# A change to a kernel

A Trainium2 kernel in Tile. Each change is traced through the code before it is run; then its result is given, and at the end why.

## The inputs

From the reference program:

~~~python
D_MODEL = 1024
BATCH = 1
SEQ = 256
DEPTH = 2
CHUNK = 64
HEAD_DIM = 64
EPS = 1e-6
ATTN_HEADS = 8
ATTN_WIDTH = ATTN_HEADS * HEAD_DIM
LEFT_CHUNKS = 8
BAND_CHUNKS = LEFT_CHUNKS + 1
BAND_LEN = BAND_CHUNKS * CHUNK
MAX_REL = 128
REL_TABLE = MAX_REL + CHUNK
SSM_WIDTH = D_MODEL // 4
SSM_GROUP = 16
SSM_GROUPS = SSM_WIDTH // SSM_GROUP
SSM_STATE = 64
DT_MIN = 1e-3
DT_MAX = 1e-1
RET_HEADS = 4
RET_WIDTH = RET_HEADS * HEAD_DIM
ROPE_BASE = 10000.0
MIX_WIDTH = ATTN_WIDTH + SSM_WIDTH + RET_WIDTH
IN_WIDTH = 3 * ATTN_WIDTH + SSM_WIDTH + 4 * RET_WIDTH
N_GROUPS = 4
EXPERTS_PER_GROUP = 8
N_EXPERTS = N_GROUPS * EXPERTS_PER_GROUP
TOP_K = 2
EXPERT_FF = 256
kernel_name = "hybrid_streaming_encoder_hmoe"
~~~

The reference program's inputs, by name, type and shape:

~~~text
x: float32 [1, 256, 1024]
c: float32 [1, 1024]
norm1_g: float32 [2, 1024]
norm2_g: float32 [2, 1024]
w_ada: float32 [2, 1024, 6144]
b_ada: float32 [2, 6144]
w_in: float32 [2, 1024, 2816]
attn_rel_bias: float32 [2, 8, 192]
ssm_a_re: float32 [2, 16, 64]
ssm_a_im: float32 [2, 16, 64]
ssm_log_dt: float32 [2, 16]
ssm_b_re: float32 [2, 16, 64, 16]
ssm_b_im: float32 [2, 16, 64, 16]
ssm_c_re: float32 [2, 16, 16, 64]
ssm_c_im: float32 [2, 16, 16, 64]
ssm_d: float32 [2, 256]
ssm_w_glu: float32 [2, 256, 256]
ssm_b_glu: float32 [2, 256]
ret_gn_g: float32 [2, 256]
w_out: float32 [2, 1024, 1024]
moe_w_group: float32 [2, 1024, 4]
moe_b_group: float32 [2, 4]
moe_w_expert: float32 [2, 1024, 32]
moe_b_expert: float32 [2, 32]
moe_w_gate: float32 [2, 32, 1024, 256]
moe_w_up: float32 [2, 32, 1024, 256]
moe_w_down: float32 [2, 32, 256, 1024]
final_g: float32 [1024]
~~~

## The kernel

This version passes the check below. Parts that the changes do not touch are left out, as marked.

~~~python
import collections
import contextlib
import numpy as np
import concourse.bacc as bacc
import concourse.bass as bass
import concourse.tile as tile
from concourse import mybir
from concourse.bass_utils import run_bass_kernel_spmd
F32 = mybir.dt.float32
F32R = mybir.dt.float32r
BF16 = mybir.dt.bfloat16
I32 = mybir.dt.int32
AF = mybir.ActivationFunctionType
ALU = mybir.AluOpType
AX = mybir.AxisListType
L = 2
S = 256
D = 1024
NE = 32
# ... lines 20 to 31 stand in the diff
        out[n] = (o, o + w)
        o += w
    return out, o
PAR, NPAR = _cols([("bglu", 2), ("dskip", 2), ("gng", 2), ("bre", 256), ("bim", 256), ("cre", 256), ("cim", 256),
                   ("wglu", 512)])
PRB, NPRB = _cols([("rb", 40), ("wr", 320)])
CST, NCST = _cols([("c", 8), ("g1n", 16), ("g2n", 16), ("bada", 96), ("are", 16), ("aim", 16), ("ldt", 16),
                   ("ident", 128), ("tri", 128), ("iota", 64), ("d8", 8), ("cos", 64), ("sin", 64),
                   ("decay", 16), ("fg", 8)])
def body(tc, I, O):
    nc = tc.nc
    V, G, A, PE, SP = nc.vector, nc.gpsimd, nc.scalar, nc.tensor, nc.sync
    with tc.tile_pool(name="cp", bufs=1) as cp, tc.tile_pool(name="ring", bufs=NW) as ring, \
            tc.tile_pool(name="pp", bufs=2, space=bass.MemoryType.PSUM) as pp:
        cnt = [0]
        def nm(s):
            cnt[0] += 1
# ... lines 49 to 55 stand in the diff
        @contextlib.contextmanager
        def phase(name):
            with tc.tile_pool(name=nm(name), bufs=1, reuse_waits="tile") as a, \
                    tc.tile_pool(name=nm(name), bufs=1, reuse_waits="tile") as b:
                now[:] = name, a, b
                yield
        def sb(shape, tag, dt=F32):
            name, a, b = now
            return (a if tag in FIRST[name] else b).tile(shape, dt, name=nm(tag), tag=tag, bufs=BUFS[name].get(tag, 1))
        def tagged(tag):
            return lambda shape, dt=F32: sb(shape, tag, dt)
        b4, b2, y2, b1_ = (tagged(t) for t in ("b4", "b2", "y2", "b1"))
        def big(dt=F32):
            return sb([128, 2048], "big", dt)
# ... lines 70 to 73 left out
        def wload(src, t=None):
            if t is None:
                t = ring.tile([128, 2048], F32, name=nm("w"), tag="w")
            SP.dma_start(t, src)
# ... lines 78 to 81 left out
        def load_win(l, i):
            return ahead.pop((l, i), None) or wload(I["win"][l, i])
# ... lines 84 to 89 left out
        def wslot():
            i = turn[0] % (NW + NW2 + NW3)
            turn[0] += 1
            if i < NW2:
                return sb([128, 2048], "ring2")
            if i < NW2 + NW:
                return ring.tile([128, 2048], F32, name=nm("w"), tag="w")
            return sb([128, 2048], "ring3")
        def load_gu(l, e, h):
            t = wslot()
            src = I["wgu"][l, e, h] if isinstance(e, int) else I["wgu"][l, bass.ds(e, 1), h].rearrange("o p n -> (o p) n")
            SP.dma_start(t, src)
            return t.rearrange("p (k n) -> p k n", k=4)
        def load_wd(l, e):
            t = wslot().rearrange("p (f n) -> p f n", f=2)
            src = I["moe_w_down"][l, e] if isinstance(e, int) else \
                I["moe_w_down"][l, bass.ds(e, 1)].rearrange("o r n -> (o r) n")
            SP.dma_start(t, src.rearrange("(f p) n -> p f n", p=128))
            return t.rearrange("p f (h n) -> p f h n", h=2)
        def part_gu(l, e, k):
            t = y2([128, 512])
# ... lines 111 to 113 left out
        def part_wd(l, e, f, h):
            t = y2([128, 512])
# ... lines 116 to 130 left out
        def C(n):
            return cst[:, CST[n][0]:CST[n][1]]
# ... lines 133 to 139 left out
        ident = C("ident")
# ... lines 141 to 145 left out
        V.tensor_copy(tri_bf, C("tri"))
        th = cp.tile([128, 8], F32, name="cth")
        A.activation(th, C("c"), AF.Tanh, scale=0.5)
        c1 = cp.tile([128, 8], F32, name="cc1")
        V.scalar_tensor_tensor(c1, th, 1.0, C("c"), op0=ALU.add, op1=ALU.mult)
        V.tensor_scalar(c1, c1, 0.5, None, op0=ALU.mult)
        modT = [cp.tile([128, 48], F32, name=f"modT{l}") for l in range(L)]
        def ada_mm(acc, k, w):
            for t in range(4):
                PE.matmul(acc[32 * t:32 * t + 32, :], c1[:, k:k + 1].to_broadcast([128, 32]), w[:, t * 512:(t + 1) * 512],
# ... lines 156 to 162 left out
        def ada_slot(l, j):
# ... lines 164 to 169 left out
            w = ahead.pop((l, "ada", j), None) or load_ada(l, g, k)
# ... lines 171 to 173 left out
        def ada_row(acc):
            row = y2([128, 512])
# ... lines 176 to 178 left out
        def ada_gate(l, g, acc):
            row = y2([128, 512])
            V.tensor_tensor(row, acc, bias_row.pop((l, g)), op=ALU.add)
            gr = gates[l, g] = b4([128, 1024]) if g == 1 else cp.tile([128, 1024], F32, name=nm("gr2"), tag="gr2")
            for h in range(2):
                o = 32 * (2 * g - 2 + h)
                A.dma_start(gr[:, h * 512:(h + 1) * 512], row[o:o + 32, :].unsqueeze(1).to_broadcast([32, 4, 512]))
            return row
        def ada_biased(l, g, row):
            tp = ps("tr")
# ... lines 189 to 193 left out
            tp = ps("tr")
# ... lines 195 to 201 left out
        def along(v, dst, h):
            p = ps("tr")
            for f in range(4):
                col = v[:, h * 4 + f:h * 4 + f + 1]
                PE.matmul(p[:, f * 128:(f + 1) * 128], col.to_broadcast([128, 128]), ident, start=True, stop=True)
            A.activation(dst[:, h * 512:(h + 1) * 512], p, AF.Copy)
# ... lines 208 to 217 left out
        def mean_square(ss):
            v = sb([128, 2], "ssv")
            V.tensor_tensor(v, ss[:, :, 0], ss[:, :, 1], op=ALU.add)
            V.tensor_scalar(v, v, 1.0 / D, EPS, op0=ALU.mult, op1=ALU.add)
# ... lines 222 to 228 left out
        def rms(dst, eng):
            r = rms_scale(dst[:, 0, 0:512])
            V.tensor_scalar(dst[:, 0], x[:, 0], r[:, 0:1], None, op0=ALU.mult)
            if eng is A:
                A.activation(dst[:, 1], x[:, 1], AF.Copy, scale=r[:, 1:2])
            else:
                V.tensor_scalar(dst[:, 1], x[:, 1], r[:, 1:2], None, op0=ALU.mult)
        def round_(dst, src, scale):
            MAGIC = 12582912.0
            V.tensor_scalar(dst, src, scale, MAGIC, op0=ALU.mult, op1=ALU.add)
            V.tensor_scalar(dst, dst, -MAGIC, None, op0=ALU.add)
        LN2H, LN2L = 0.693359375, -2.12194440e-4
        COEF = [1.0 / 5040, 1.0 / 720, 1.0 / 120, 1.0 / 24, 1.0 / 6, 0.5, 1.0]
        def expm1(src, w, tag):
            xx = sb([128, w], tag + "x")
            V.tensor_scalar(xx, src, -87.3, 88.0, op0=ALU.max, op1=ALU.min)
# ... lines 245 to 272 left out
        def mod2pi(dst, src, n):
            round_(n, src, 1.0 / TWO_PI)
            V.scalar_tensor_tensor(dst, n, -C1, src, op0=ALU.mult, op1=ALU.add)
            V.scalar_tensor_tensor(dst, n, -C2, dst, op0=ALU.mult, op1=ALU.add)
            V.scalar_tensor_tensor(dst, n, -C3, dst, op0=ALU.mult, op1=ALU.add)
            V.tensor_scalar(dst, dst, PI, -PI, op0=ALU.min, op1=ALU.max)
        def sincos(sn, cs, ang, half, neg=False):
            A.activation(sn, ang, AF.Sin, scale=(-1.0 if neg else 1.0))
            A.activation(half, ang, AF.Sin, scale=0.5)
            V.tensor_tensor(half, half, half, op=ALU.mult)
            V.tensor_scalar(cs, half, -2.0, 1.0, op0=ALU.mult, op1=ALU.add)
# ... lines 284 to 290 left out
        def s5_prep():
            ldt = C("ldt")
            _, dt = expm1(ldt, 16, "e1")
            live = sb([128, 16], "live")
            V.tensor_scalar(live, ldt, -87.3, None, op0=ALU.is_ge)
            V.tensor_tensor(dt, dt, live, op=ALU.mult)
            zr = sb([128, 16], "zr")
            V.tensor_tensor(zr, C("are"), dt, op=ALU.mult)
            phi = sb([128, 16], "phi")
            V.tensor_tensor(phi, C("aim"), dt, op=ALU.mult)
# ... lines 301 to 316 left out
            V.tensor_tensor(m2, C("are"), C("are"), op=ALU.mult)
            V.tensor_tensor(t, C("aim"), C("aim"), op=ALU.mult)
# ... lines 319 to 321 left out
            V.tensor_tensor(t, nr, C("are"), op=ALU.mult)
            V.tensor_tensor(t2, ni, C("aim"), op=ALU.mult)
            V.tensor_tensor(t, t, t2, op=ALU.add)
            V.tensor_tensor(co_re, t, m2, op=ALU.mult)
            V.tensor_tensor(t, ni, C("are"), op=ALU.mult)
            V.tensor_tensor(t2, nr, C("aim"), op=ALU.mult)
# ... lines 328 to 333 left out
            V.tensor_scalar(t16, C("iota")[:, 0:16], -1.0, None, op0=ALU.add)
            t16 = t16[:, None, :].to_broadcast([128, 16, 16])
            for src, tc_, ts_ in ((ph, fine_c, fine_s), (ph16, crs_c, crs_s)):
                ang = b1_([128, 16, 16])
                red = b1_([128, 16, 16])
                nn = b1_([128, 16, 16])
                V.tensor_tensor(ang, src.unsqueeze(2).to_broadcast([128, 16, 16]), t16, op=ALU.mult)
                mod2pi(red, ang, nn)
                sincos(ts_, tc_, red, nn, neg=True)
        def s5_layer_prep(l):
# ... lines 344 to 346 left out
            cr = co_re[:, l * 8:(l + 1) * 8].unsqueeze(2).to_broadcast([128, 8, 32])
            ci = co_im[:, l * 8:(l + 1) * 8].unsqueeze(2).to_broadcast([128, 8, 32])
            for q in range(2):
                b1 = b1_([128, 8, 32])
                b2 = b1_([128, 8, 32])
                V.tensor_tensor(b1, bre, (cr, ci)[q], op=ALU.mult)
                V.tensor_tensor(b2, bim, (ci, cr)[q], op=ALU.mult)
                V.tensor_tensor(b1, b1, b2, op=(ALU.subtract, ALU.add)[q])
                z = sb([128, 2, 128], "bT")
                p = ps("tr")
                b1f = b1.rearrange("p t c -> p (t c)")
# ... lines 358 to 360 left out
                bt.append(z)
            ncim = b1_([128, 256])
# ... lines 363 to 365 left out
            hg = sb([128, 2], "hgn")
            V.tensor_scalar(hg, Pm(l, "gng"), 0.5, None, op0=ALU.mult)
            return bt, ncim, hb, hg
        def s5(l, prep, uT, yT):
            E_, z_, end = {}, {}, {}
            def tables(st):
                q = l * 8 + st
                E = E_[st] = b2([128, 2, 256])
                t1 = b1_([128, 16, 16])
                t2 = b1_([128, 16, 16])
                fc = fine_c[:, q, None, :].to_broadcast([128, 16, 16])
                fs = fine_s[:, q, None, :].to_broadcast([128, 16, 16])
                gc = crs_c[:, q, :].unsqueeze(2).to_broadcast([128, 16, 16])
                gs = crs_s[:, q, :].unsqueeze(2).to_broadcast([128, 16, 16])
# ... lines 380 to 387 left out
            def inner(st0):
                bus = [ps("sc").rearrange("p (h s) -> p h s", h=2) for _ in range(2)]
# ... lines 390 to 396 left out
            def scan(st, bu):
                q = l * 8 + st
                E = E_.pop(st)
                m1 = b2([128, 2, 256])
                m2 = b2([128, 2, 256])
                V.tensor_tensor(m1, bu, E[:, 0, None, :].to_broadcast([128, 2, 256]), op=ALU.mult)
                V.tensor_tensor(m2, bu, E[:, 1, None, :].to_broadcast([128, 2, 256]), op=ALU.mult)
# ... lines 404 to 406 left out
                r = radius[:, q:q + 1].to_broadcast([128, 256])
                for c in range(2):
                    V.tensor_tensor_scan(w[:, c], r, m1[:, c], 0.0, ALU.mult, ALU.add)
                z1 = b2([128, 2, 256])
                z2 = m1
                V.tensor_tensor(z1, w, E[:, 0, None, :].to_broadcast([128, 2, 256]), op=ALU.mult)
                V.tensor_tensor(z2, w, E[:, 1, None, :].to_broadcast([128, 2, 256]), op=ALU.mult)
# ... lines 414 to 427 left out
            def finish():
                v = b2([128, 2, 256])
# ... lines 430 to 432 left out
                t = b2([128, 2, 256])
# ... lines 434 to 455 left out
        def attention(l, qT, kT, v, bias, yT):
            s_, p_ = {}, {}
            def scores(hp):
                scs = [ps("sc") for _ in range(2)]
                for a, b, q0, k1 in ((0, 256, 128, 256), (256, 384, 0, 128)):
                    for j, sc in enumerate(scs):
                        o = slice(64 * j, 64 * j + 64)
# ... lines 463 to 466 left out
            def softmax(h, sc):
                s = s_[h] = y2([128, 512])
# ... lines 469 to 479 left out
            def turn(h):
                s = s_.pop(h)
                tp = ps("tr")
# ... lines 483 to 485 left out
                pT = p_[h] = y2([128, 512])
                A.activation(pT[:, 0:384], tp[:, 0:384], AF.Copy)
            def mix(hp):
                op = ps("ac")
                pT = [p_.pop(2 * hp + j) for j in range(2)]
                for t in range(2):
                    for j in range(2):
                        o, hc = 64 * j, slice((2 * hp + j) * 64, (2 * hp + j) * 64 + 64)
                        q, k = ((slice(0, 256), slice(0, 256)), (slice(128, 256), slice(256, 384)))[t]
# ... lines 495 to 499 left out
        def retention(prep, qkr, vgr, yT):
            cos = C("cos").rearrange("p (t f) -> p t f", t=2)
            sin = C("sin").rearrange("p (t f) -> p t f", t=2)
            T_ = {}
            def start():
                T_["q"], T_["k"] = (y2([128, 2, 256]) for _ in range(2))
                T_["s"] = [y2([128, 512])[:, 0:384] for _ in range(4)]
            def rope(t):
                a = T_["a", t] = y2([128, 16, 32])
                b = y2([128, 8, 2, 32])
                qv = qkr[:, t].rearrange("p (h f) -> p h f", f=32)
                qv2 = qkr[:, t].rearrange("p (h j f) -> p h j f", j=2, f=32)
                sb8 = sin[:, t, None, :].to_broadcast([128, 8, 32])
                V.tensor_tensor(a, qv, cos[:, t, None, :].to_broadcast([128, 16, 32]), op=ALU.mult)
# ... lines 514 to 518 left out
            def turn(t):
                af = T_.pop(("a", t)).rearrange("p h f -> p (h f)")
                tp = ps("tr")
                for c in range(4):
                    PE.transpose(tp[:, c * 128:(c + 1) * 128], af[:, c * 128:(c + 1) * 128], ident)
                tk = slice(t * 128, (t + 1) * 128)
                for i, n in enumerate("qk"):
                    A.activation(T_[n][:, :, tk], tp[:, i * 256:(i + 1) * 256].rearrange("p (c s) -> p c s", c=2), AF.Copy)
            def scores(c):
                scs = [ps("sc") for _ in range(2)]
                kTr, qTr = T_["k"], T_["q"]
                for a, b, k0, q0 in ((0, 256, 0, 0), (256, 384, 128, 128)):
                    for j, sc in enumerate(scs):
                        o = slice(64 * j, 64 * j + 64)
                        PE.matmul(sc[:, a:b], kTr[o, c, k0:k0 + 128], qTr[o, c, q0:256], start=True, stop=True,
                                  tile_position=(64 * j, 0))
                for j, sc in enumerate(scs):
                    s = T_["s"][2 * c + j]
                    d = [C("decay")[:, t * 8 + 4 + 2 * c + j:][:, 0:1] for t in range(2)]
                    for t in range(2):
                        q = slice(256 * t, 256 * t + 128)
                        V.scalar_tensor_tensor(s[:, q], sc[:, q], d[t], C("tri"), op0=ALU.mult, op1=ALU.mult)
                    A.activation(s[:, 128:256], sc[:, 128:256], AF.Copy, scale=d[0])
            def mix(t):
                sT = T_["s"]
                yp = ps("tr")
                for h in range(4):
                    ye, vc = yp[:, h * 64:(h + 1) * 64], slice(h * 64, (h + 1) * 64)
                    PE.matmul(ye, sT[h][:, t * 128:(t + 1) * 128], vgr[:, 0, vc], start=True, stop=(t == 0))
                    if t:
                        PE.matmul(ye, sT[h][:, 256:384], vgr[:, 1, vc], start=False, stop=True)
                y = b1_([128, 4, 64])
                V.tensor_tensor(y, yp[:, 0:256].rearrange("p (h e) -> p h e", h=4),
                                C("decay")[:, t * 8:t * 8 + 4].unsqueeze(2).to_broadcast([128, 4, 64]), op=ALU.mult)
                mu = sb([128, 4], "rmu")
                V.tensor_reduce(mu, y, axis=AX.X, op=ALU.add)
                V.tensor_scalar(mu, mu, 1.0 / 64, None, op0=ALU.mult)
                V.tensor_tensor(y, y, mu.unsqueeze(2).to_broadcast([128, 4, 64]), op=ALU.subtract)
                sq = b1_([128, 4, 64])
                V.tensor_tensor(sq, y, y, op=ALU.mult)
                var = sb([128, 4], "rvar")
                V.tensor_reduce(var, sq, axis=AX.X, op=ALU.add)
                V.tensor_scalar(var, var, 1.0 / 64, EPS, op0=ALU.mult, op1=ALU.add)
                r = rsqrt(var, 4, "rv")
                V.tensor_tensor(y, y, r.unsqueeze(2).to_broadcast([128, 4, 64]), op=ALU.mult)
                tg = T_["g", t] = b1_([128, 256])
# ... lines 565 to 568 left out
            def out(t):
                tg = T_.pop(("g", t))
                tp = ps("tr")
                for c in range(2):
                    PE.transpose(tp[:, c * 128:(c + 1) * 128], tg[:, c * 128:(c + 1) * 128], ident)
                tk = slice(t * 128, (t + 1) * 128)
# ... lines 575 to 590 left out
        def product(a, get_w, ks, turned, evac, step, banks=None, last=True):
            pt = banks or [ps("mm") for _ in range(2)]
            n = len(ks)
            whs = {}
            def half(i, t):
                k = ks[i]
                first, end = banks is None and i == 0, last and i == n - 1
                if turned:
                    for f in range(2):
                        fs = slice((2 * t + f) * 128, (2 * t + f + 1) * 128)
# ... lines 601 to 603 left out
                else:
                    ts_ = slice(t * 128, (t + 1) * 128)
# ... lines 606 to 610 left out
            for i in range(n):
                whs[i] = split_w(get_w(ks[i]))
                half(i, 0)
                if not last or i < n - 3:
                    half(i, 1)
                elif i == n - 1:
                    done(0)
                    for j in range(n - 3, n):
                        half(j, 1)
# ... lines 620 to 622 left out
        def mixing(l, pre, xn, r4):
            todo = collections.defaultdict(list)
            def at(g, f, *args):
                todo[g].append((f, args))
            def run(g):
                for f, args in todo.pop(g, ()):
                    f(*args)
            with tc.manual_schedule(engines={mybir.EngineType.PE}):
# ... lines 631 to 637 left out
                yT = [big(F32R).rearrange("p (c s) -> p c s", c=8) for _ in range(2)]
# ... lines 639 to 645 left out
                h2 = [early(F32R).rearrange("p (c s) -> p c s", c=8) for _ in range(2)]
                sh, a = mod(l, 0), sb([128, 8], "acol")
                V.scalar_tensor_tensor(a, mod(l, 1), 1.0, Pm(l, "g1n"), op0=ALU.add, op1=ALU.mult)
                for c in range(0, 8, 2):
                    p = ps("tr").rearrange("p (c s) -> p c s", c=2)
# ... lines 651 to 653 left out
                    h = y2([128, 2, 256])
# ... lines 655 to 663 left out
                for k2 in range(4):
                    for k in (0, 1):
                        for f in range(2):
                            fs = slice(k * 256 + f * 128, k * 256 + (f + 1) * 128)
# ... lines 668 to 706 left out
                qT = b4([128, 4, 256])
                kT = b4([128, 4, 256])
                v = b4([128, 2, 512])
                att = {}
                def attend():
                    bias = [sb([128, 1024], "r4").rearrange("p (h k) -> p h k", h=4) for _ in range(2)]
# ... lines 713 to 721 left out
                def to_token(dst):
                    return lambda t, p: A.activation(dst[:, t], p, AF.Copy)
# ... lines 724 to 739 left out
                def out_chunk(k):
                    bank[:] = product(yT, out_w(0), [k], False, None, lambda i: None, banks=list(bank) or None, last=False)
                fill = [(out_chunk, (k,)) for k in (6, 7, 4, 5)]
                def next_fill():
                    if fill:
                        f, args = fill.pop(0)
# ... lines 746 to 755 left out
                def to_x(h):
                    hs = slice(h * 512, (h + 1) * 512)
                    def evac(t, p):
                        tmp = y2([128, 512])
                        V.tensor_tensor(tmp, p, gr1[:, hs], op=ALU.mult)
                        V.tensor_tensor(x[:, t, hs], x[:, t, hs], tmp, op=ALU.add)
# ... lines 762 to 765 left out
                squares.append(ss)
                scr = y2([128, 512])
# ... lines 768 to 772 left out
        def route_prep(l):
# ... lines 774 to 776 left out
            V.scalar_tensor_tensor(a2, mod(l, 4), 1.0, Pm(l, "g2n"), op0=ALU.add, op1=ALU.mult)
            p = ps("tr")
            for k in range(8):
                PE.matmul(p[0:40, 0:1], wr[:, k, :], sh2[:, k:k + 1], start=(k == 0), stop=(k == 7))
            lc = cp.tile([40, 1], F32, name=nm("lc"), tag="lc")
            A.activation(lc, p[0:40, 0:1], AF.Copy)
            V.tensor_tensor(wr, wr, a2.unsqueeze(2).to_broadcast([128, 8, 40]), op=ALU.mult)
            rbs[l] = lc
        def route_bias(l):
            p = ps("tr")
            PE.matmul(p[:, 0:40], rbs[l].to_broadcast([40, 128]), ident[0:40, 0:40], start=True, stop=True)
            V.tensor_tensor(Pm(l, "rb"), Pm(l, "rb"), p[:, 0:40], op=ALU.add)
        def route(l, filler, scaled):
            wr = Pm(l, "wr").rearrange("p (k n) -> p k n", k=8)
# ... lines 791 to 797 stand in the diff
                return p
            def logits(h, t):
                for c in range(4):
                    PE.matmul(pl[:, t * 40:(t + 1) * 40], xT[h, t][:, c * 128:(c + 1) * 128], wr[:, 4 * h + c, :],
                              start=(h + c + t == 0), stop=(h == 1 and c == 3), skip_group_check=True)
            ss = squares.pop()
            scr = y2([128, 512])
            row_squares(ss, 1, 0, scr)
            for h, t in ((0, 0), (0, 1), (1, 0)):
                p = turned(h, t)
                A.activation(xT[h, t], p, AF.Copy)
            logits(0, 0)
            p = turned(1, 1)
            logits(0, 1)
            filler(1)
            scr = y2([128, 512])
# ... lines 814 to 816 left out
            V.tensor_copy(xT[1, 1], p)
# ... lines 818 to 825 left out
            filler(5)
            def flat(a):
                return a.rearrange("p n e -> p (n e)")
            def wide(a):
                return a.unsqueeze(2).to_broadcast([128, 10, 8])
            def first_max(src, tag):
                m = sb([128, 10], tag + "m")
                V.tensor_reduce(m, src, axis=AX.X, op=ALU.max)
                at_ = sb([128, 10, 8], tag + "a")
                V.tensor_tensor(at_, src, wide(m), op=ALU.is_equal)
                V.tensor_tensor(at_, at_, C("d8")[:, None, :].to_broadcast([128, 10, 8]), op=ALU.mult)
                f = sb([128, 10], tag + "f")
                V.tensor_reduce(f, at_, axis=AX.X, op=ALU.max)
# ... lines 839 to 845 stand in the diff
            m2, at2, f2 = first_max(ev2, "b")
            def experts_of(a, w):
                return a.rearrange("p (t g) e -> p t g e", t=2)[:, :, 0:4, 0:w]
            o4 = oh1.rearrange("p (t g) e -> p t g e", t=2)[:, :, 4, 0:4].unsqueeze(3).to_broadcast([128, 2, 4, 8])
            at3 = sb([128, 10, 8], "at3")
            V.scalar_tensor_tensor(flat(at3), flat(oh1), 8.0, flat(at2), op0=ALU.mult, op1=ALU.max)
            V.tensor_tensor(experts_of(at3, 8), experts_of(at3, 8), o4, op=ALU.mult)
            mb = sb([128, 2, 32], "mb", dt=BF16)
            V.tensor_tensor(mb.rearrange("p t (g e) -> p t g e", g=4), experts_of(at3, 8),
                            experts_of(f2.unsqueeze(2), 1).to_broadcast([128, 2, 4, 8]), op=ALU.is_ge)
            pq = ps("tr")
            PE.matmul(pq[:, 0:32], tri_bf, mb[:, 0], start=True, stop=True)
            PE.matmul(pq[:, 32:64], ones_bf, mb[:, 0], start=True, stop=False)
            PE.matmul(pq[:, 32:64], tri_bf, mb[:, 1], start=False, stop=True)
            posm = sb([128, 2, 32], "posm")
            V.tensor_tensor(posm, pq[:, 0:64].rearrange("p (t e) -> p t e", t=2), mb, op=ALU.mult)
            cmi = sb([128, 1], "cmi", dt=I32)
# ... lines 863 to 868 stand in the diff
                V.tensor_tensor(ge, lg[:, :, 32:36], m5[:, :, 4:5].to_broadcast([128, 2, 4]), op=ALU.subtract)
                e = sb([128, 2, 5], "ee")
                V.tensor_tensor(e.rearrange("p t g -> p (t g)"), m2, m1, op=ALU.subtract)
                A.activation(ge, ge, AF.Exp)
                A.activation(e, e, AF.Exp)
                gs = sb([128, 2], "gs")
                V.tensor_reduce(gs, ge, axis=AX.X, op=ALU.add)
                w1 = sb([128, 2, 5], "w1")
                V.tensor_scalar(w1, e, 1.0, None, op0=ALU.add)
                V.tensor_tensor(w1, w1, gs.unsqueeze(2).to_broadcast([128, 2, 5]), op=ALU.mult)
# ... lines 879 to 885 stand in the diff
                V.tensor_tensor(flat(both), flat(both), flat(wa), op=ALU.add)
                V.tensor_tensor(comb.rearrange("p t (g e) -> p t g e", g=4), experts_of(both, 8), o4, op=ALU.mult)
            def order():
                pc = ps("ac")
                PE.matmul(pc[:, 0:32], ones_bf, mb[:, 0], start=True, stop=False)
                PE.matmul(pc[:, 0:32], ones_bf, mb[:, 1], start=False, stop=True)
                cnt = sb([128, 32], "cnt")
                V.tensor_copy(cnt, pc[:, 0:32])
# ... lines 894 to 909 stand in the diff
                V.tensor_copy(numi, num)
                posd, comd = sb([128, 2, DYN], "posd"), sb([128, 2, DYN], "comd")
                for t in range(2):
                    sorted_(posd[:, t], posm[:, t, FIX:NE])
                for t in range(2):
                    sorted_(comd[:, t], comb[:, t, FIX:NE])
                V.memset(less, 0.0)
                V.tensor_scalar(less[:, FIX:NE], rank, HEAVY + 0.5, float(CAP - LIGHT), op0=ALU.is_gt, op1=ALU.mult)
                V.tensor_tensor(cnt, cnt, less, op=ALU.add)
                cm = sb([128, 1], "cm")
                V.tensor_reduce(cm, cnt, axis=AX.X, op=ALU.max)
                V.tensor_copy(cmi, cm)
                return numi, posd, comd
            less = sb([128, 32], "less")
            return posm, comb, cmi, r, weights, order, less
        def matrix(D_, at, pos, w):
            n = pos.shape[2]
            for t in range(2):
                V.tensor_tensor(D_[:, t, at:at + n * w].rearrange("p (e s) -> p e s", s=w),
                                C("iota")[:, None, 0:w].to_broadcast([128, n, w]),
                                pos[:, t].unsqueeze(2).to_broadcast([128, n, w]), op=ALU.is_equal)
        def experts(posm, comb, xhi, xlo, a2, sh2, gr2, l, ahead=True, D0=None, between=None, order=None, more=True,
                    late=None):
            hg, Dm = {}, {}
            rounds = []
            if ahead:
                numi, posd, comd = order
                _, num = nc.values_load_multi_w_load_instructions(
                    numi[0:1, :], engines=(mybir.EngineType.SP,), min_val=FIX, max_val=NE - 1,
                    skip_runtime_bounds_check_because="sums of a permutation's 0/1 rows times FIX..NE-1")
                at_ = {"fixed": 0, "heavy": FIX, "light": FIX + HEAVY}
# ... lines 941 to 957 stand in the diff
                gathered(blk, slice(0, rounds[last[blk]][1] + 128), 1)
            def gathered(blk, ss, n):
                pc = {}
                w = ss.stop - ss.start
                for c0 in range(0, 8, n):
                    for i in range(0, 4, 2):
                        for c in range(c0, c0 + n):
                            if i == 0:
                                pc[c] = ps(("tr", "ac")[c // 2 % 2])[:, 0:w]
                            cs = slice(c * 128, (c + 1) * 128)
                            for t in range(2):
                                PE.matmul(pc[c], (xlo if i else xhi)[:, t, cs], Dm[blk][:, t, ss],
# ... lines 970 to 976 stand in the diff
                        else:
                            V.tensor_scalar(h, pc[c], a2[:, c:c + 1], sh2[:, c:c + 1], op0=ALU.mult, op1=ALU.add)
            def slots(r):
                blk, po, w, _, cmb, es = rounds[r]
                Dc = b1_([128, 2, 128])
                for t in range(2):
                    G.tensor_tensor(Dc[:, t].rearrange("p (e s) -> p e s", s=w),
                                    Dm[blk][:, t, po:po + 128].bitcast(F32).rearrange("p (e s) -> p e s", s=w),
                                    cmb[:, t].unsqueeze(2).to_broadcast([128, len(es), w]), op=ALU.mult)
                tp = ps("tr")
                for t in range(2):
# ... lines 988 to 1006 stand in the diff
                    PE.matmul(gu[o:o + w, :], hg[blk, k][:, po + o:po + o + w],
                              ws[k // 4][j][:, k % 4] if ahead else part_gu(l, es[j], k),
                              start=(k == 0), stop=(k == 7), tile_position=(0, o))
                si = b1_([128, 256])
                A.activation(si, gu[:, 0:256], AF.Silu)
                act = b1_([128, 256])
                V.scalar_tensor_tensor(act, gu[:, 256:512], cw, si, op0=ALU.mult, op1=ALU.mult)
                return act
            def turned(act):
                tq = ps("mm")
                for f in range(2):
                    PE.transpose(tq[:, f * 128:(f + 1) * 128], act[:, f * 128:(f + 1) * 128], ident)
                aT = b1_([128, 256])
                A.activation(aT, tq[:, 0:256], AF.Copy)
                return aT
            def down(r, aT):
# ... lines 1023 to 1029 stand in the diff
                    PE.matmul(yp[h][o:o + w, :], aT[:, f * 128 + o:f * 128 + o + w],
                              wd[j][:, f, h] if ahead else part_wd(l, es[j], f, h),
                              start=(f == 0), stop=(f == 1), tile_position=(0, o))
                return yp
            def outputs(yp, end=False):
                out = []
                for h in range(2):
                    y = y2([128, 512]) if end else sb([128, 512], "y")
                    V.tensor_tensor(y, yp[h], gr2[:, h * 512:(h + 1) * 512], op=ALU.mult)
                    if end:
                        out.append((y, None))
                        continue
                    yh = y2([128, 512], F32R)
                    A.activation(yh, y, AF.Copy)
                    yl = y2([128, 512], F32R)
                    V.tensor_tensor(yl, y, yh.bitcast(F32), op=ALU.subtract)
                    out.append((yh, yl))
                return out
            def scatter(sT, ys):
                for h, (yh, yl) in enumerate(ys):
                    hs = slice(h * 512, (h + 1) * 512)
                    for t in range(2):
                        p = ps(("ac", "tr")[h])
                        to = sT[:, t * 128:(t + 1) * 128]
                        if yl is None:
                            PE.matmul(p, to.bitcast(F32), yh, start=True, stop=True)
                        else:
                            PE.matmul(p, to, yh, start=True, stop=False)
                            PE.matmul(p, to, yl, start=False, stop=True)
# ... lines 1059 to 1066 stand in the diff
            sTs, ys, aT = {}, {}, {}
            def downs(r, end=False):
                ys[r] = outputs(down(r, aT.pop(r)), end)
            def scatters(n):
                for r in sorted(ys)[:len(ys) - n]:
                    scatter(sTs.pop(r), ys.pop(r))
            def run(rs):
                with tc.manual_schedule(engines={mybir.EngineType.PE}):
                    for r in rs:
                        blk, po, _, _, _, es = rounds[r]
                        if r == 0:
# ... lines 1078 to 1091 stand in the diff
                        aT[r] = turned(act)
# ... lines 1093 to 1106 stand in the diff
            gr2 = gates[l, 2]
            turn[0] = 0
            nxt = [(k, load_ada(l + 1, 0, k, wslot())) for k in range(8)] if more else []
            acc = ps("ac") if more else None
            def filler(n):
                for k, w in nxt[:n]:
                    ada_mm(acc, k, w)
                    if k == 7:
                        ada_finish(l + 1, 0, ada_row(acc))
                del nxt[:n]
            sh2, a2 = mod(l, 3), a2s[l]
            xhi = big(F32R).rearrange("p (t d) -> p t d", t=2)
            xlo = big(F32R).rearrange("p (t d) -> p t d", t=2)
            def scaled(r):
                for t in range(2):
                    for h in range(2):
                        hs = slice(h * 512, (h + 1) * 512)
                        if t and h:
                            G.tensor_scalar(xhi[:, t, hs], x[:, t, hs], r[:, t:t + 1], None, op0=ALU.mult)
                        else:
# ... lines 1127 to 1146 stand in the diff
                        experts(posr, comb, xhi, xlo, a2, sh2, gr2, l, ahead=False)
            fg = []
            def late():
                fg.append(big())
                for h in range(2):
                    along(cst[:, CST["fg"][0]:CST["fg"][1]], fg[0], h)
            experts(posm, comb, xhi, xlo, a2, sh2, gr2, l, D0=D0, between=overflow, order=ordered, more=more,
                    late=None if more else late)
            if not more:
                final(fg[0])
            if more:
                fetch(l + 1)
        def final(fg):
            out = O["out"].rearrange("o (t p) d -> p (o t) d", p=128)
            o = big().rearrange("p (t d) -> p t d", t=2)
            ss = sb([128, 2, 2], "ss")
            scr = y2([128, 512])
# ... lines 1164 to 1169 left out
            for t in range(2):
                for h in (1, 0):
                    hs = slice(h * 512, (h + 1) * 512)
# ... lines 1173 to 1183 left out
        for l in range(L):
            more = l + 1 < L
            with phase("mix"):
                xn = early().rearrange("p (t d) -> p t d", t=2)
                r4 = [sb([128, 2, 512], "r4") for _ in range(2)]
# ... lines 1189 to 1193 left out
            with phase("moe"):
                moe(l, more)
            if more:
                load_prb(l + 1, SP)
def _constants():
# ... lines 1199 to 1206 left out
    decay = np.concatenate([0.125 * np.exp(lg * tok), np.exp(-lg * tok)], axis=2).astype(f)
    out = {
        "ident": np.eye(128, dtype=f), "tri": (p[:, None] <= p[None, :]).astype(f),
        "iota": np.broadcast_to(np.arange(1, CAP + 1, dtype=f), (128, CAP)),
# ... lines 1211 to 1215 left out
def prepare(inp):
# ... lines 1217 to 1236 left out
    for l in range(L):
        wr = np.concatenate([inp["moe_w_expert"][l], inp["moe_w_group"][l], np.zeros((D, 4), f)], axis=1)
# ... lines 1239 to 1242 left out
        for n, src, perm in (("bre", "ssm_b_re", (0, 1, 2)), ("bim", "ssm_b_im", (0, 1, 2)),
                             ("cre", "ssm_c_re", (0, 2, 1)), ("cim", "ssm_c_im", (0, 2, 1))):
            a = inp[src][l].transpose(perm).reshape(8, 2, 64, 16)
# ... lines 1246 to 1268 left out
    bias = np.stack([rb[:, :, off], rb[:, :, dia]], axis=2)
    bias = np.ascontiguousarray(bias.transpose(0, 3, 1, 2, 4)).reshape(L, 128, 2048)
    badar = np.repeat(inp["b_ada"].reshape(L, 3, 4, 1, 512)[:, 1:], 32, axis=3).reshape(L, 2, 128, 512)
# ... lines 1272 to 1276 left out
def kernel(**inputs):
    arrays = prepare(inputs)
    nc = bacc.Bacc("TRN2", target_bir_lowering=False, num_devices=1, dynamic_dma_scratch_size=1024)
    I = {}
    feed = {}
    for n, a in arrays.items():
        a = np.ascontiguousarray(a)
        feed[f"in_{n}_dram"] = a
        I[n] = nc.dram_tensor(f"in_{n}_dram", a.shape, mybir.dt.from_np(a.dtype), kind="ExternalInput").ap()
    O = {"out": nc.dram_tensor("out_0_dram", (1, S, D), F32, kind="ExternalOutput").ap()}
# ... lines 1287 to 1290 left out
~~~

## The check

Each version is built for the chip and then run in the instruction-level simulator with its race detector on. The run must end, and the outputs must be finite and agree with the reference within bounds. A version can fail by a data race, a semaphore race, a deadlock, NaN or inf, wrong values, a read of memory that it has not written, or a refusal by the build. The simulator fills memory that was never written with NaN and refuses most reads of bytes that still belong to an earlier tile. Tile gives a tile its slot at its first write; tiles of one tag take their slots in the order in which the code first writes them, while other ready work may be reordered; a deadlock over slots is found when the kernel is built.

## Change 1, to the kernel above

~~~diff
--- before.py
+++ after.py
@@ -20,12 +20,13 @@
 CAP = 64
 FIX, HEAVY, LIGHT = 6, 6, 32
 DYN = NE - FIX
+HALF = 3
 ORDER = ["fixed"] * 3 + ["light", "heavy"] * 3 + ["light"] * 2
 EPS = 1e-6
 PRIO = 200
 NW = 7
 NW2 = 8
-NW3 = 2
+NW3 = 4
 def _cols(spec):
     out, o = {}, 0
     for n, w in spec:
@@ -49,7 +50,7 @@
             return f"{s}_{cnt[0]}"
         BUFS = {"mix": {"early": 3, "b2": 13, "bT": 2, "r4": 2, "big": 2, "b4": 4, "y2": 8, "b1": 6, "wh": 5,
                         "mx": 4, "smx": 4},
-                "moe": {"ring2": NW2, "ring3": NW3, "big": 2, "b4": 1, "b2": 8, "y2": 4, "b1": 8, "cw": 3},
+                "moe": {"ring2": NW2, "ring3": NW3, "big": 2, "D": 2, "hg": 8, "y2": 4, "b1": 4, "sT": 3, "cw": 3},
                 "prep": {"b1": 4}}
         FIRST = {"mix": {"early", "par", "b2", "bT", "uT", "r4"}, "moe": {"ring2"}, "prep": set()}
         now = []
@@ -791,7 +792,7 @@
             xT = {}
             pl = ps("sc")
             def turned(h, t):
-                xT[h, t] = b2([128, 512])
+                xT[h, t] = y2([128, 512])
                 p = ps("tr")
                 for c in range(4):
                     PE.transpose(p[:, c * 128:(c + 1) * 128], x[:, t, (4 * h + c) * 128:(4 * h + c + 1) * 128], ident)
@@ -839,7 +840,7 @@
                 return m, at_, f
             ev = lg.rearrange("p t (g e) -> p (t g) e", e=8)
             m1, at1, f1 = first_max(ev, "a")
-            oh1, oh2 = sb([128, 10, 8], "oh1"), sb([128, 10, 8], "oh2")
+            oh1 = sb([128, 10, 8], "oh1")
             V.tensor_tensor(oh1, at1, wide(f1), op=ALU.is_equal)
             ev2 = sb([128, 10, 8], "ev2")
             V.scalar_tensor_tensor(flat(ev2), flat(oh1), -1e30, flat(ev), op0=ALU.mult, op1=ALU.add)
@@ -863,6 +864,7 @@
             comb = sb([128, 2, 32], "comb")
             filler(2)
             def weights():
+                oh2 = sb([128, 10, 8], "aa")
                 V.tensor_tensor(oh2, at2, wide(f2), op=ALU.is_equal)
                 m5 = m1.rearrange("p (t g) -> p t g", t=2)
                 ge = sb([128, 2, 4], "ge")
@@ -879,7 +881,7 @@
                 V.reciprocal(w1, w1)
                 w2 = sb([128, 2, 5], "w2")
                 V.tensor_tensor(w2, w1, e, op=ALU.mult)
-                wa, both = sb([128, 10, 8], "wa"), sb([128, 10, 8], "both")
+                wa, both = sb([128, 10, 8], "ev2"), sb([128, 10, 8], "at3")
                 for o, oh, w in ((wa, oh1, w1), (both, oh2, w2)):
                     V.tensor_tensor(o, oh, w.rearrange("p t g -> p (t g)").unsqueeze(2).to_broadcast([128, 10, 8]),
                                     op=ALU.mult)
@@ -894,16 +896,24 @@
                 own = C("iota")[:, FIX - 1:NE - 1]
                 key = sb([128, DYN], "key")
                 V.scalar_tensor_tensor(key, cnt[:, FIX:NE], 64.0, own, op0=ALU.mult, op1=ALU.subtract)
-                sq = [128, DYN, DYN]
-                tmp, oh = sb(sq, "sqa"), sb(sq, "sqb")
+                H = DYN // 2
+                sq = [128, H, DYN]
+                def square():
+                    return y2([128, 512])[:, 0:H * DYN].rearrange("p (a b) -> p a b", a=H)
+                halves = [slice(0, H), slice(H, DYN)]
+                tmp, ohs = square(), [square() for _ in halves]
                 rank = sb([128, DYN], "rank")
-                V.tensor_tensor(tmp, key[:, None, :].to_broadcast(sq), key.unsqueeze(2).to_broadcast(sq), op=ALU.is_ge)
-                V.tensor_reduce(rank, tmp, axis=AX.X, op=ALU.add)
-                V.tensor_tensor(oh, C("iota")[:, 0:DYN].unsqueeze(2).to_broadcast(sq),
-                                rank[:, None, :].to_broadcast(sq), op=ALU.is_equal)
+                for hv in halves:
+                    V.tensor_tensor(tmp, key[:, None, :].to_broadcast(sq), key[:, hv].unsqueeze(2).to_broadcast(sq),
+                                    op=ALU.is_ge)
+                    V.tensor_reduce(rank[:, hv], tmp, axis=AX.X, op=ALU.add)
+                for hv, oh in zip(halves, ohs):
+                    V.tensor_tensor(oh, C("iota")[:, hv].unsqueeze(2).to_broadcast(sq),
+                                    rank[:, None, :].to_broadcast(sq), op=ALU.is_equal)
                 def sorted_(dst, src):
-                    V.tensor_tensor(tmp, oh, src[:, None, :].to_broadcast(sq), op=ALU.mult)
-                    V.tensor_reduce(dst, tmp, axis=AX.X, op=ALU.add)
+                    for hv, oh in zip(halves, ohs):
+                        V.tensor_tensor(tmp, oh, src[:, None, :].to_broadcast(sq), op=ALU.mult)
+                        V.tensor_reduce(dst[:, hv], tmp, axis=AX.X, op=ALU.add)
                 num = sb([128, DYN], "num")
                 sorted_(num, own)
                 numi = sb([128, DYN], "numi", dt=I32)
@@ -941,17 +951,17 @@
                 for r, kind in enumerate(ORDER):
                     i, n, w = at_[kind], *((4, LIGHT) if kind == "light" else (2, CAP))
                     at_[kind] += n
-                    blk, po = (0, r) if i < FIX else (1 + (r - FIX // 2) // 4, (r - FIX // 2) % 4)
+                    blk, po = r // 2, r % 2
                     j = slice(i - FIX, i - FIX + n) if i >= FIX else slice(i, i + n)
                     pos, cmb = (posd[:, :, j], comd[:, :, j]) if i >= FIX else (posm[:, :, j], comb[:, :, j])
                     rounds.append((blk, po * 128, w, pos, cmb, [num[e - FIX] if i >= FIX else e for e in range(i, i + n)]))
             else:
                 for r in range(16):
                     j = slice(2 * r, 2 * r + 2)
-                    rounds.append((r // 4, r % 4 * 128, CAP, posm[:, :, j], comb[:, :, j], [2 * r, 2 * r + 1]))
+                    rounds.append((r // 2, r % 2 * 128, CAP, posm[:, :, j], comb[:, :, j], [2 * r, 2 * r + 1]))
             last = {r[0]: i for i, r in enumerate(rounds)}
             def gather(blk):
-                Dm[blk] = b4([128, 2, 512], F32R)
+                Dm[blk] = sb([128, 2, 256], "D", F32R)
                 for b, po, w, pos, _, _ in rounds:
                     if b == blk:
                         matrix(Dm[blk], po, pos, w)
@@ -970,7 +980,7 @@
                                           start=(i + t == 0), stop=(i + t == 3))
                     for c in range(c0, c0 + n):
                         if (blk, c) not in hg:
-                            hg[blk, c] = b2([128, 512])
+                            hg[blk, c] = sb([128, 256], "hg")
                         h = hg[blk, c][:, ss]
                         if c % 2 or n > 1 and c in (0, 2):
                             A.activation(h, pc[c], AF.Identity, bias=sh2[:, c:c + 1], scale=a2[:, c:c + 1])
@@ -988,19 +998,14 @@
                     PE.transpose(tp[:, t * 128:(t + 1) * 128], Dc[:, t], ident)
                 cw = sb([128, 1], "cw")
                 V.tensor_reduce(cw, tp[:, 0:256], axis=AX.X, op=ALU.add)
-                sT = b1_([128, 256], F32R)
+                sT = sb([128, 256], "sT", F32R)
                 V.tensor_scalar(sT, tp[:, 0:256], 0.0, None, op0=ALU.is_gt)
                 return cw, sT
-            loaded = {}
-            def loads(r):
-                es = rounds[r][5]
-                loaded["gu", r] = [[load_gu(l, e, h) for e in es] for h in range(2)]
-                loaded["wd", r] = [load_wd(l, e) for e in es]
             def gate_up(r, cw):
                 blk, po, w, _, _, es = rounds[r]
                 gu = ps("mm")
                 if ahead:
-                    ws = loaded.pop(("gu", r), None) or [[load_gu(l, e, h) for e in es] for h in range(2)]
+                    ws = [[load_gu(l, e, h) for e in es] for h in range(2)]
                 for k, j in [(k, j) for k in range(8) for j in range(len(es))] if ahead else \
                         [(k, j) for j in range(len(es)) for k in range(8)]:
                     o = w * j
@@ -1023,7 +1028,7 @@
                 _, _, w, _, _, es = rounds[r]
                 yp = [ps("sc") for _ in range(2)]
                 if ahead:
-                    wd = loaded.pop(("wd", r), None) or [load_wd(l, e) for e in es]
+                    wd = [load_wd(l, e) for e in es]
                 for h, f, j in [(h, f, j) for h in range(2) for f in range(2) for j in range(len(es))] if ahead else \
                         [(h, f, j) for j in range(len(es)) for h in range(2) for f in range(2)]:
                     o = w * j
@@ -1059,8 +1064,8 @@
                         V.tensor_tensor(x[:, t, hs], x[:, t, hs], p, op=ALU.add)
             if not ahead:
                 for r in range(16):
-                    if r % 4 == 0:
-                        gather(r // 4)
+                    if r % 2 == 0:
+                        gather(r // 2)
                     cw, sT = slots(r)
                     scatter(sT, outputs(down(r, turned(gate_up(r, cw)))))
                 return
@@ -1078,14 +1083,12 @@
                             Dm[0] = D0
                             gathered(0, slice(0, 256), 4)
                         elif po == 0:
+                            scatters(0)
                             for q in list(aT):
                                 downs(q)
-                            scatters(1)
                             gather(blk)
                         cw, sTs[r] = slots(r)
                         act = gate_up(r, cw)
-                        if r == 0:
-                            gathered(0, slice(256, rounds[last[0]][1] + 128), 1)
                         scatters(0)
                         for q in list(aT):
                             downs(q)
@@ -1093,14 +1096,13 @@
                         if late and r == len(rounds) - 2:
                             late()
                         if len(es) == 4:
+                            scatters(0)
                             downs(r, r == len(rounds) - 1)
-                            scatters(1)
                     for q in list(aT):
                         downs(q)
                     scatters(0)
-            half = last[1] + 1
+            half = last[HALF] + 1
             run(range(half))
-            loads(half)
             between()
             run(range(half, len(rounds)))
         def moe(l, more):
@@ -1127,20 +1129,19 @@
                             A.activation(xhi[:, t, hs], x[:, t, hs], AF.Copy, scale=r[:, t:t + 1])
             with tc.manual_schedule(engines={mybir.EngineType.PE, mybir.EngineType.DVE}):
                 posm, comb, cmi, r, weights, order, less = route(l, filler, scaled)
-                D0 = b4([128, 2, 512], F32R)
+                D0 = sb([128, 2, 256], "D", F32R)
                 matrix(D0, 0, posm[:, :, 0:4], CAP)
                 for h in range(2):
                     hs = slice(h * 512, (h + 1) * 512)
                     for t in range(2):
                         V.scalar_tensor_tensor(xlo[:, t, hs], x[:, t, hs], r[:, t:t + 1], xhi[:, t, hs].bitcast(F32),
                                                op0=ALU.mult, op1=ALU.subtract)
-                matrix(D0, 4 * CAP, posm[:, :, 4:FIX], CAP)
             weights()
             ordered = order()
             def overflow():
                 n = nc.values_load(cmi[0:1, 0:1], min_val=0, max_val=S)
                 with tc.If(n > CAP):
-                    posr = sb([128, 2, 32], "posr")
+                    posr = sb([128, 10, 8], "oh1").rearrange("p n e -> p (n e)")[:, 0:64].rearrange("p (t e) -> p t e", t=2)
                     V.tensor_tensor(posr, posm, less.unsqueeze(1).to_broadcast([128, 2, 32]), op=ALU.add)
                     with tc.For_i(0, S // CAP, 1):
                         V.tensor_scalar(posr, posr, -float(CAP), None, op0=ALU.add)
~~~

### Trace

1. Hunks, in order.
- Constants: `HALF = 3` is new; `NW3` goes from 2 to 4, so `ring3` gains two 8 KiB slots and `wslot` counts modulo 19.
- `BUFS["moe"]`: `b4` and `b2` go; `D` 2, `hg` 8 and `sT` 3 appear; `b1` goes from 8 to 4; `big` stays 2 and `y2` stays 4.
- `route.turned`: `xT` moves from `b2` to `y2`.
- `oh2`, `wa`, `both` reuse tags `aa`, `ev2`, `at3`; `oh2` moves into `weights`.
- `order`: the 26x26 squares become halves of 13x26 in three `y2` tiles.
- `rounds`: blocks become pairs, `r // 2`; the overflow form likewise. `Dm` is [128, 2, 256], tag `D`; `hg` is [128, 256].
- `sT` gets its own tag; `loads`/`loaded` go; the `scatters` calls move; the second gather of round 0 goes; `half = last[HALF] + 1`.
- `D0` shrinks to 256 columns; `posr` takes tag `oh1`.

2. Space. In bytes per partition: ring3 +16384, hg against b2 -8192, b1 -4096, sT +3072, the two squares -2 x 2704, oh2/wa/both -960, posr -256, D against b4 0. The net is +544 before padding. The full total cannot be formed because lines are left out; growth is small.

3. Does `xT` in `y2` run out of four slots? First writes: `scr`, xT[0,0], xT[0,1], xT[1,0], then the second `scr`, then xT[1,1]. The second `scr` takes the slot of the first, dead after `row_squares`. xT[1,1] can take that of xT[0,0], whose reader `logits(0, 0)` is issued before `p = turned(1, 1)`. Part of the middle is left out (814 to 816, 818 to 825); the printed lines give no cycle.

4. The reused tags. `aa` is `at_` of `first_max(ev, "a")`, last read by `V.tensor_tensor(oh1, at1, wide(f1), ...)`, before `weights`. `ev2` is last read in `first_max(ev2, "b")`; `at3` is last read by `mb`, also before `weights`. `oh1` is read in `weights`, and `posr` is written only in `overflow`. All four old tiles are dead by then.

5. The halves. H = 13; `halves` are 0:13 and 13:26. `rank[:, hv]` sums `key[j] >= key[i]` over the last axis for i in hv, as before. `oh` has rows iota in hv, columns rank. `sorted_` writes `dst[:, hv]` for both halves, so all 26 columns are written. 13 x 26 = 338 columns fit in 512. Three `y2` tiles of four are held; `ada_row`'s tile comes from `filler(2)`, earlier.

6. Rounds by hand. `ORDER` has 11 entries: fixed 0-2, light 3, heavy 4, light 5, heavy 6, light 7, heavy 8, light 9, light 10. Blocks: 0 = {0,1}, 1 = {2,3}, 2 = {4,5}, 3 = {6,7}, 4 = {8,9}, 5 = {10}. So `last[3]` = 7 and `half` = 8. `D0` holds experts 0 to 3, rounds 0 and 1, 256 columns: `gathered(0, slice(0, 256), 4)` matches. Block 5 writes and reads only columns 0:128, as `rounds[10][1] + 128` = 128.

7. Can `hg` (8), `D` (2), `b1` (4), `sT` (3) starve? A new block's eight `hg` follow the `gate_up` of the previous block's last round in PE order. `D` alternates behind `slots`. In `b1`, the worst moment holds aT(r-1), si(r), act(r) with Dc(r) already transposed; `downs` then frees aT(r-1) before `turned` writes aT(r). For `sT`: at an odd round, r-2 may await scatter, r-1 awaits down, r is new: three, and `scatters(0)` follows. These suffice.

8. `y2` in `outputs`: at most four tiles per round (`yh`, `yl` twice). Each `downs` is now preceded by `scatters(0)`, and `aT` holds one entry, so the previous four are read on PE first. No cycle here.

9. Moving the block boundaries also moves the last reader of `xhi` and `xlo`. Who else wants tag `big`? `late` does: `fg.append(big())`, then `along` ending in `A.activation(dst[:, h * 512:(h + 1) * 512], p, AF.Copy)`. In the moe phase `big` has 2 slots, and `xhi` and `xlo` fill both. The third `big` tile gets a slot at that first activation, and only after `xhi` or `xlo` has had all its accesses.

10. When is that? Formerly `blk = 1 + (r - 3) // 4` for later rounds put the last `po == 0` at r = 7, so the last `gathered` stood before `late`. `late` runs at `r == len(rounds) - 2`, which is 9. Now round 10 has `po` = 0 and calls `gather(5)`, whose matmuls read `(xlo if i else xhi)[:, t, cs]`. The last access of both tiles comes after `late`.

11. Could PE simply run ahead to `gather(5)`? `run` holds PE in code order by `tc.manual_schedule(engines={mybir.EngineType.PE})`. At r = 9, after `aT[9]`, `late` puts four matmuls for h = 0 into one `ps("tr")` bank and four for h = 1 into a second. `pp` has `bufs=2`, so both `tr` banks are held until the two activations read them. Those activations wait for a `big` slot.

12. Next on PE: round 9 is light, so `len(es) == 4` and `scatters(0)` scatters round 8. Its h = 1 part takes `ps(("ac", "tr")[h])`, a `tr` bank, with none free. Even past that, `gather(5)` itself uses `tr` for c = 0. So PE waits for a `tr` bank, the bank waits for the activation, the activation waits for `xhi` or `xlo`, and these wait for PE's `gather(5)`. The cycle closes on every schedule in the last layer, where `more` is false and `late` is passed. For layer 0, `late` is None.

13. Remaining places. The removed `loads(half)` is matched by direct `load_gu` and `load_wd` calls in `gate_up` and `down`; no wait goes with it in the code. `wslot` with `NW3 = 4` still maps indices 15 to 18 to `ring3`. The overflow pairs, 16 rounds in 8 blocks, gather at even r before use. `posr` takes 64 of 80 columns in a [2, 32] view. No further fault is seen.

14. Weighing. The space sum is another open point, and it grows by about half a KiB. The cycle of steps 9 to 12 does not depend on timing or data. Deadlocks over slots are found when the kernel is built, so the forecast is a build that stops on the third `big` tile in layer 1.

Verdict before the run: it deadlocks (chance of passing: 4 in 100).

### Result

The version deadlocked.

~~~text
DeadlockException: Deadlock detected!
Tile big_3290_11571 (needed by I-11577, InstActivation from kernel.py::208) is waiting for a slot of tag 'big' of pool 'moe_2021' (bufs=2); all of that tag's slots are held by big_2022_7630, big_2023_7631.
Tile tr_3295_11592 (needed by I-11593, InstMatmult from kernel.py::1062) is waiting for a slot of tag 'tr' of pool 'pp' (bufs=2); all of that tag's slots are held by tr_3291_11572, tr_3292_11578.
If the tiles on a line above must be live at the same time, raise bufs= for their tag or give some of them another tag.
  line 1288, in kernel: with tile.TileContext(nc) as tc:
~~~

## Trying a fix

Steps 9 to 12 found it. Layer 1's `big_3290_11571` waits behind `big_2022_7630` and `big_2023_7631`, `xhi` and `xlo`; `tr_3295_11592`, in `scatter`, waits behind `late`'s `tr_3291_11572` and `tr_3292_11578`. `late` must follow `gather(5)`, so it moves to round 10; a third `big` costs 8 KiB.

~~~diff
--- before.py
+++ after.py
@@ -1094,5 +1094,5 @@
                             downs(q)
                         aT[r] = turned(act)
-                        if late and r == len(rounds) - 2:
+                        if late and r == len(rounds) - 1:
                             late()
                         if len(es) == 4:
~~~

In round 10 `gather(5)` precedes `late` in PE order, so the last readers of `xhi` and `xlo` no longer wait for its activations, and both `tr` banks can drain. No space is added. `final` takes the other `big` slot, as before. The end of layer 1 was not scheduled in the failed build, and no run has yet checked races or values; the printed tail shows no second cycle. Chance of passing: 85 in 100.

The patched version passed the check.

The pass confirms that calling `late()` in round 10, after `gather(5)`, removes the cycle over `big` and the `tr` banks. It cures the fault and keeps the whole change; it was not run on a chip. It gives up the chance for `late`'s matmuls to stand before `gather(5)`. Calling `late()` just before `final(fg[0])`, once `experts` has returned, would also put it after `gather(5)` in code order, though outside the PE order that `run` pins; it was not tried.

## Why change 1 failed

The deciding rule comes from the check's text: a tile gets its slot at its first write, and a deadlock over slots is found when the kernel is built. A PE order fixed by `tc.manual_schedule` therefore must not put a matmul that waits for a slot, here the `tr` bank of `scatter`, ahead of PE reads that must come before that slot is freed, directly or through another engine. Before the change, the last block opened at round 7, ahead of `late` at round 9.

On a chip. The build stops while the instructions are being ordered, so no program exists and nothing reaches a chip.

The trace in hindsight. The forecast was right, and steps 9 to 12 decided it.

Step 7 is false in "r-2 may await scatter, r-1 awaits down, r is new: three". At an odd round r-2 has already been scattered before `slots(r)`: round 1 by the `scatters(0)` after `gate_up` of round 2, rounds 3 and 5 at the start of rounds 4 and 6, and round 7 at the end of the first `run`. So at most two `sT` tiles are live; the conclusion that three slots suffice stands.

The patched version passed without touching a size or tag. That settles the space sum of step 2 and the `y2` order of step 3, which rested partly on left-out lines.

To carry over. When blocks of a loop are regrouped, recompute the last iteration that reads each long-lived tile, and check that nothing ahead of that read in the pinned engine order waits, directly or through other slots, for the first write of a later tile that needs the same slot.
